# A change to a kernel

A Trainium2 kernel in Tile for eight cores. Each change is traced through the code before it is run; then its result is given, and at the end why.

## The inputs

From the reference program:

~~~python
D_MODEL = 1024
BATCH = 1
SEQ = 1024
DEPTH = 2
CHUNK = 64
EPS = 1e-6
NEG_INF = -1e30
RET_HEADS = 4
RET_QK_DIM = 128
RET_V_DIM = 256
ATT_HEADS = 8
ATT_HEAD_DIM = 64
ATT_PAST_CHUNKS = 8
MAX_REL = 128
SGU_BLOCK = 128
SGU_GROUPS = 8
SGU_WIDTH = 2048
FFN_HIDDEN = 2816
CONV_WIDTH = 3
RET_QK_W = RET_HEADS * RET_QK_DIM
RET_V_W = RET_HEADS * RET_V_DIM
ATT_W = ATT_HEADS * ATT_HEAD_DIM
AB_IN_W = 2 * RET_QK_W + 2 * RET_V_W + 3 * ATT_W
AB_OUT_W = RET_V_W + ATT_W
N_EVEN = (DEPTH + 1) // 2
N_ODD = DEPTH // 2
kernel_name = "hybrid_retention_chunkattn_gmlp_convffn"
_first_inputs = setup_float32
_narrow_inputs = setup_float32
~~~

The reference program's inputs, by name, type and shape, before any split over the cores:

~~~text
x: bfloat16 [1, 1024, 1024]
attn_norm_g: bfloat16 [2, 1024]
ffn_norm_g: bfloat16 [2, 1024]
ab_w_in: bfloat16 [1, 1024, 4608]
ab_w_out: bfloat16 [1, 1536, 1024]
ab_rel_bias: bfloat16 [1, 8, 257]
c_w_in: bfloat16 [1, 1024, 4096]
c_ln_g: bfloat16 [1, 2048]
c_ln_b: bfloat16 [1, 2048]
c_w_s: bfloat16 [1, 8, 128, 128]
c_b_s: bfloat16 [1, 8, 128]
c_w_out: bfloat16 [1, 2048, 1024]
ffn_w_up: bfloat16 [2, 1024, 5632]
ffn_conv_w: bfloat16 [2, 3, 5632]
ffn_conv_b: bfloat16 [2, 5632]
ffn_w_down: bfloat16 [2, 2816, 1024]
final_norm_g: bfloat16 [1024]
~~~

## The kernel

This version passes the check below.

~~~python
import ml_dtypes
import numpy as np
from concourse import bass, mybir
from concourse.kernels.custom_comms.operand import get_peer_info
from concourse.libnrt import PhysicalAddress, logical_to_physical_core_id
A = mybir.ActivationFunctionType
ALU = mybir.AluOpType
AX = mybir.AxisListType
BF = mybir.dt.bfloat16
F32 = mybir.dt.float32
G8 = [list(range(8))]
EPS = 1e-6
def input_shard_spec():
    return {}
def _tables():
    bf = ml_dtypes.bfloat16
    out = {}
    eye = np.eye(128, dtype=np.float32)
    rev = eye[:, ::-1]
    i, j = np.arange(128)[:, None], np.arange(128)[None, :]
    wmask = ((j // 64) <= (i // 64)).astype(np.float32)
    out["id"] = eye.astype(bf)
    out["cb"] = np.concatenate([rev, wmask, np.ones((128, 128))], axis=1).astype(bf)
    half = 64
    inv = (1.0 / (10000.0 ** np.linspace(0.0, 1.0, half, dtype=np.float32))).astype(np.float32)
    ang = np.arange(1024, dtype=np.float32)[None, :] * inv[:, None]
    cos = np.cos(ang.astype(np.float64))
    sin = np.sin(ang.astype(np.float64))
    cos = np.concatenate([cos, cos], 0)
    sin = np.concatenate([sin, -sin], 0)
    t = np.arange(1024)
    lg = np.log1p(-np.exp2(-5.0 - np.arange(4)))
    dec = np.exp(lg[:, None] * (t[None, :] - 512))
    cs = np.stack([cos, sin], 1)
    rt = []
    for c in range(8):
        d = dec[c // 2][None, None, :]
        rt.append(cs / d * 128.0 ** -0.5 if c % 2 else cs * d)
    out["rt"] = np.stack(rt).astype(bf)
    pc = np.zeros((8, 128, 128 + 1 + 8), np.float32)
    for c in range(8):
        h = c // 2
        ji, ii = np.arange(128)[:, None], np.arange(128)[None, :]
        pc[c, :, 0:128] = np.where(ii // 64 >= ji // 64, np.exp(lg[h] * (np.abs(ii - ji) - (ii - ji))), 0.0)
        pc[c, :, 128] = (np.arange(128) >= 64) == (c % 2 == 1)
        pc[c, :, 129 + 2 * h : 131 + 2 * h] = 0.5
    out["pc"] = pc
    return out
def kernel(tc, ins, outs):
    from contextlib import ExitStack
    with ExitStack() as es:
        es.enter_context(tc.manual_schedule(engines={mybir.EngineType.SP}))
        _body(tc, ins, outs, es)
def _body(tc, ins, outs, es):
    from contextlib import ExitStack
    nc = tc.nc
    V, S, P, T, Q = nc.vector, nc.scalar, nc.gpsimd, nc.tensor, nc.sync
    out = outs[0]
    tabs = {k: nc.inline_tensor(v, name="tab_" + k) for k, v in _tables().items()}
    pid = Q.partition_id()
    pid2 = pid // 2
    ds = bass.ds
    def dep(frm, to):
        tc.add_manual_dep(frm.ins, to.ins.name, mybir.DependencyInfo(mybir.DependencyClass.Sync, mybir.DependencyReason.DATA), reason="order")
    def core_at(arm, rank):
        core = arm.logical - arm.logical % 8 + rank
        return PhysicalAddress.from_phys(logical_to_physical_core_id(core, arm.node_id_4), node_id=arm.node_id_4)
    sb = lambda name, bufs: es.enter_context(tc.sbuf_pool(name=name, bufs=bufs))
    const = sb("const", 1)
    wd = sb("wd", 5)
    wi = sb("wi", 2)
    act1 = sb("act1", 1)
    act2 = sb("act2", 2)
    small = sb("small", 4)
    dram = es.enter_context(tc.tile_pool(name="dram", bufs=1, space=bass.MemoryType.DRAM))
    abes = ExitStack()
    psT = abes.enter_context(tc.psum_pool(name="psT", bufs=4))
    psA = abes.enter_context(tc.psum_pool(name="psA", bufs=2))
    ab1 = abes.enter_context(tc.sbuf_pool(name="ab1", bufs=1))
    ab2 = abes.enter_context(tc.sbuf_pool(name="ab2", bufs=2))
    def mm2():
        return psA.tile([128, 1024], F32, name="mm", tag="mm")
    def trp():
        return psT.tile([128, 1024], BF, name="tr", tag="tr")
    xo = const.tile([128, 1024], BF, name="xo")
    Q.dma_start(out=xo[:], in_=ins["x"][0, ds(pid * 128, 128), :])
    ident_ = const.tile([128, 128], BF, name="ident_")
    Q.dma_start(out=ident_[:], in_=tabs["id"][:, :])
    ident = ident_[:]
    gb0 = ab2.tile([128, 1024], BF, name="gb0", tag="rt1")
    Q.dma_start(out=gb0[:], in_=ins["attn_norm_g"][0, :].partition_broadcast(128))
    cb = const.tile([128, 384], BF, name="cb")
    rev, wmask, ones = (cb[:, 128 * a : 128 * a + 128] for a in range(3))
    identf = const.tile([128, 128], F32, name="identf")
    P.tensor_copy(identf[:], ident)
    amask = const.tile([128, 640], BF, name="amask")
    P.memset(amask[:], 0.0)
    P.memset(amask[64:128, 0:64], 1e30)
    P.memset(amask[0:64, 576:640], 1e30)
    extd = dram.tile([1, 384], BF, name="extd")
    Q.dma_start(out=extd[0:1, 0:257], in_=ins["ab_rel_bias"][0, ds(pid, 1), :])
    win = ins["ab_w_in"][0].rearrange("(a p) f -> p a f", p=128)
    wab = wi.tile([128, 8, 576], BF, name="wab", tag="wi")
    rtab = ab1.tile([128, 2, 1024], BF, name="rtab")
    pc = const.tile([128, 137], F32, name="pc")
    def lw(off, base, mul, w):
        return Q.dma_start(out=wab[:, :, off : off + w], in_=win[:, :, ds(mul + base, w)])
    lw(0, 0, (pid % 2) * 512 + pid2 * 128, 128)
    wsrc = const.tile([128, 512], BF, name="wsrc")
    P.memset(wsrc[:], 0.0)
    def warm(n):
        t = psT.tile([128, 512], F32, name="warm", tag="tr")
        for _ in range(n):
            T.matmul(t[:], wsrc[:, 0:128], wsrc[:], start=True, stop=True)
    half_ = const.tile([128, 8], F32, name="half_")
    P.memset(half_[:], -0.5)
    ss = small.tile([128, 1], F32, name="ss")
    junk0 = ab2.tile([128, 1024], BF, name="junk0", tag="rt2")
    S.activation(junk0[:], xo[:], A.Square, scale=1.0 / 32.0, accum_out=ss[:])
    hb0 = ab2.tile([128, 1024], BF, name="hb0", tag="xs")
    V.tensor_tensor(out=hb0[:], in0=xo[:], in1=gb0[:], op=ALU.mult)
    s2 = small.tile([128, 1], F32, name="s2")
    V.tensor_scalar(out=s2[:], in0=ss[:], scalar1=EPS, scalar2=None, op0=ALU.add)
    rs = small.tile([128, 1], F32, name="rs")
    P.tensor_tensor(out=rs[:], in0=s2[:], in1=half_[:, 0:1], op=ALU.pow)
    xs = ab2.tile([128, 1024], BF, name="xs", tag="xs")
    hq = [act1.tile([128, 8, 4, 128], BF, name=f"hTab{c}", tag=f"hT{c}") for c in range(2)]
    hk = lambda k: hq[k // 4][:, :, k % 4, :]
    with tc.collective(replica_groups=G8, shared_outs=[t[:] for t in hq], sems=3) as cc:
        for i, (k0, nk) in enumerate(((0, 2), (2, 2), (4, 4))):
            sl = slice(128 * k0, 128 * (k0 + nk))
            V.tensor_scalar(out=xs[:, sl], in0=hb0[:, sl], scalar1=rs[:], scalar2=None, op0=ALU.mult)
            pt = trp()
            for k in range(nk):
                T.transpose(pt[:, 128 * k : 128 * k + 128], xs[:, 128 * (k0 + k) : 128 * (k0 + k) + 128], ident)
            m = ab1.tile([128, nk, 128], BF, name=f"m0{i}")
            src, dst = pt[:, 0 : 128 * nk], m[:].rearrange("p k f -> p (k f)")
            mi = V.tensor_copy(dst, src) if i != 1 else S.activation(dst, src, A.Copy)
            land = hq[k0 // 4][:, :, k0 % 4 : k0 % 4 + nk, :]
            inc = cc.remote_dma_broadcast_einops(land, m[:], remote_sem=cc.sems[i], repeat="R p k f -> S p R k f")
            cc.wait_inc(cc.sems[i], inc, acquire=[land])
    m_c1 = mi
    dep(lw(128, 3072, pid * 64, 64), m_c1)
    lw(192, 3584, pid * 64, 64)
    last = extd[0:1, 256:257]
    Q.dma_start(out=extd[0:1, 257:384], in_=bass.AP(last.tensor, last.offset, [[0, 127], [1, 1]]))
    Q.dma_start(out=rtab[:], in_=tabs["rt"][ds(pid, 1), :, :, :].rearrange("a p t f -> (a p) t f"))
    lw(256, 1024, pid * 128, 128)
    lw(384, 4096, pid * 64, 64)
    lw(448, 2048, pid * 128, 128)
    Q.dma_start(out=pc[:], in_=tabs["pc"][ds(pid, 1), :, :].rearrange("a p f -> (a p) f"))
    mpr, mcol, sel = pc[:, 0:128], pc[:, 128:129], pc[:, 129:137]
    Q.dma_start(out=cb[:], in_=tabs["cb"][:, :])
    hank = ab1.tile([128, 256], BF, name="hank")
    base = extd[0:1, 1:257]
    Q.dma_start(out=hank[:], in_=bass.AP(base.tensor, base.offset, [[1, 128], [1, 256]]))
    b256 = const.tile([128, 1], BF, name="b256")
    Q.dma_start(out=b256[:], in_=bass.AP(base.tensor, base.offset + 255, [[0, 128], [1, 1]]))
    cwr = const.tile([16, 352], BF, name="cwr")
    for gu in range(2):
        Q.dma_start(out=cwr[8 * gu : 8 * gu + 6, :],
                    in_=ins["ffn_conv_w"].rearrange("l t f -> (l t) f")[:, ds(pid * 352 + 2816 * gu, 352)])
        Q.dma_start(out=cwr[8 * gu + 6 : 8 * gu + 8, :], in_=ins["ffn_conv_b"][:, ds(pid * 352 + 2816 * gu, 352)])
    wsr = const.tile([128, 128], BF, name="wsr")
    Q.dma_start(out=wsr[:], in_=ins["c_w_s"][0, ds(pid, 1), :, :].rearrange("a p f -> (a p) f"))
    bsb = const.tile([128, 128], BF, name="bsb")
    Q.dma_start(out=bsb[:], in_=ins["c_b_s"][0, ds(pid, 1), :].to_broadcast([128, 128]))
    lnr = const.tile([4, 128], BF, name="lnr")
    for k, nm in enumerate(("c_ln_g", "c_ln_b")):
        Q.dma_start(out=lnr[2 * k : 2 * k + 2, :], in_=ins[nm][0, ds(pid * 256, 256)].rearrange("(a p) -> a p", p=128))
    bulk = []
    def bl(d, gate=None):
        if len(bulk) >= 3:
            dep(d, bulk[-3])
        if gate is not None:
            dep(d, gate)
        bulk.append(d)
    def load_wd(src_fn, kt, kp=128, gate=None):
        t = wd.tile([128, 8, 1024], BF, name="wd", tag="wd")
        for r in range(kt):
            bl(Q.dma_start(out=t[:kp, r, :], in_=src_fn(r)), gate)
        return t
    def load_up(l, gate=None):
        t = wi.tile([128, 8, 704], BF, name="wup", tag="wi")
        src = ins["ffn_w_up"][l].rearrange("(a p) f -> p a f", p=128)
        for a in range(0, 8, 4):
            for gu in range(2):
                bl(Q.dma_start(out=t[:, a : a + 4, 352 * gu : 352 * gu + 352],
                               in_=src[:, a : a + 4, ds(pid * 352 + 2816 * gu, 352)]), gate)
        return t
    def load_down(l, ft, gate=None):
        src = ins["ffn_w_down"][l].rearrange("(r q) d -> q r d", q=352)
        m = 128 if ft < 2 else 96
        return load_wd(lambda r: src[128 * ft : 128 * ft + m, r, :], 8, m, gate)
    def load_gain(k, nm, l, pool):
        t = pool.tile([128, 1024], BF, name=f"gbc{k}")
        src = ins[nm][l, :] if l is not None else ins[nm][:]
        bl(Q.dma_start(out=t[:], in_=src.partition_broadcast(128)))
        return t
    wos = ins["ab_w_out"][0].rearrange("(a p) d -> p a d", p=128)
    wo = [load_wd(lambda r: wos[:, r, :], 8), load_wd(lambda r: wos[:, 8 + r, :], 4)]
    gbc = [load_gain(0, "ffn_norm_g", 0, const)]
    wu0 = load_up(0)
    wdn0 = [load_down(0, 0), load_down(0, 1)]
    msab = ExitStack()
    msab.enter_context(tc.manual_schedule(engines={mybir.EngineType.PE, mybir.EngineType.Activation, mybir.EngineType.DVE}))
    warm(8)
    rab = lambda k, hf: hk(k)[:, 4 * hf : 4 * hf + 4, :]
    pqk = mm2()
    pps = [(pqk[:, 0:512], pqk[:, 512:1024]), tuple(psT.tile([128, 512], F32, name="pq", tag="tr")[:] for _ in range(2))]
    def pj(i, k0, k1):
        for hf in range(2):
            for k in range(k0, k1):
                T.matmul(pps[i][hf], wab[:, k, 128 * i : 128 * i + 128], rab(k, hf), start=k == 0, stop=k == 7)
    pj(0, 0, 2)
    warm(4)
    pj(0, 2, 4)
    warm(2)
    pj(0, 4, 8)
    raw = ab2.tile([128, 1024], BF, name="raw", tag="xs")
    for hf in range(2):
        S.activation(raw[:, 512 * hf : 512 * hf + 512], pps[0][hf], A.Copy)
    t1 = ab2.tile([128, 1024], BF, name="rt1", tag="rt1")
    V.tensor_tensor(out=t1[:], in0=raw[:], in1=rtab[:, 0, :], op=ALU.mult)
    t2 = ab2.tile([128, 1024], BF, name="rt2", tag="rt2")
    V.tensor_tensor(out=t2[0:64, :], in0=raw[64:128, :], in1=rtab[64:128, 1, :], op=ALU.mult)
    V.tensor_tensor(out=t2[64:128, :], in0=raw[0:64, :], in1=rtab[0:64, 1, :], op=ALU.mult)
    mine = ab1.tile([128, 1024], BF, name="mine")
    V.tensor_tensor(out=mine[:], in0=t1[:], in1=t2[:], op=ALU.add)
    qk = ab1.tile([128, 2, 1024], BF, name="qk")
    mva = act1.tile([128, 8, 8, 2], F32, name="mva", tag="mva")
    ccs = ExitStack()
    cq = ccs.enter_context(tc.collective(replica_groups=G8, shared_outs=[qk[:], mva[:]], sems=2))
    for arm in tc.SwitchCoreId([mybir.EngineType.Pool], n=128):
        rank = arm.logical % 8
        n = 0
        for r in (rank ^ 1, rank):
            peer = core_at(arm, r)
            to = get_peer_info(arm.pa, peer)
            cq.remote_dma(qk[:, rank % 2, :], mine[:], remote_sem=cq.sems[0], pid=to.peer_pid, routing_id=to.peer_routing_id, dma_engine_mask=to.peer_dma_mask)
            n += bin(get_peer_info(peer, arm.pa).peer_dma_mask).count("1")
        cq.wait_inc(cq.sems[0], n, acquire=[qk[:]])
    qT, kT = qk[:, 0, :], qk[:, 1, :]
    pj(1, 0, 8)
    qb = ab1.tile([64, 1024], BF, name="qb")
    kb = ab1.tile([64, 1024], BF, name="kb")
    for hf in range(2):
        sl = slice(512 * hf, 512 * hf + 512)
        S.activation(qb[:, sl], pps[1][hf][0:64, :], A.Copy, scale=-0.125)
        V.tensor_copy(kb[:, sl], pps[1][hf][64:128, :])
    bias = ab1.tile([128, 640], F32, name="bias")
    def make_bias():
        hp = psT.tile([128, 256], F32, name="hp", tag="tr")
        for b in range(2):
            T.matmul(hp[:, 128 * (1 - b) : 128 * (1 - b) + 128], hank[:, 128 * b : 128 * b + 128], rev, start=True, stop=True)
        nb256 = const.tile([128, 1], F32, name="nb256")
        V.tensor_scalar(out=nb256[:], in0=b256[:], scalar1=-1.0, scalar2=None, op0=ALU.mult)
        V.tensor_scalar(out=bias[:, 0:384], in0=amask[:, 0:384], scalar1=nb256[:], scalar2=None, op0=ALU.add)
        V.tensor_tensor(out=bias[:, 384:640], in0=amask[:, 384:640], in1=hp[:, 0:256], op=ALU.subtract)
    vv = ab1.tile([128, 8, 193], BF, name="vv")
    P.memset(vv[:, :, 192:193], 1.0)
    sg = ab1.tile([128, 8, 128], BF, name="sg")
    live = {}
    def vP(n):
        ps = psT.tile([128, 320], F32, name="vg", tag="tr")
        for k in range(8):
            T.matmul(ps[:], hk(k)[:, n, :], wab[:, k, 256:576], start=k == 0, stop=k == 7)
        live["v", n] = ps
    def vE(n):
        ps = live.pop(("v", n))
        th = ab2.tile([128, 128], BF, name="th")
        S.activation(th[:], ps[:, 192:320], A.Tanh, scale=0.5)
        S.activation(vv[:, n, 0:192], ps[:, 0:192], A.Copy)
        V.scalar_tensor_tensor(out=sg[:, n, :], in0=th[:], scalar=1.0, in1=ps[:, 192:320], op0=ALU.add, op1=ALU.mult)
    rsb = ab1.tile([128, 8, 128], F32, name="rsb", tag="rtab")
    mv = ab1.tile([128, 8, 2], F32, name="mv")
    stS = ab1.tile([128, 128], BF, name="stS")
    km = ab1.tile([128, 4, 128], BF, name="km")
    def rS(hh, p):
        J = 4 * hh + 2 * p
        ps = mm2()
        t = ab2.tile([128, 2, 512], BF, name=f"st{p}", tag=f"st{p}")
        for b in range(2):
            w = (4 - 2 * p - b) * 128
            jj = 128 * (J + b)
            T.matmul(ps[:, 512 * b : 512 * b + w], kT[:, jj : jj + 128], qT[:, jj : jj + w], start=True, stop=True)
        pv = ps[:].rearrange("p (b f) -> p b f", b=2)
        V.tensor_tensor(out=t[:, :, 0:128], in0=pv[:, :, 0:128], in1=mpr.unsqueeze(1).to_broadcast([128, 2, 128]), op=ALU.mult)
        for b in range(2):
            w = (4 - 2 * p - b) * 128
            if w > 128:
                S.activation(t[:, b, 128:w], pv[:, b, 128:w], A.Copy)
        live["s", hh, p] = t
    def rO(hh):
        rp = psT.tile([128, 512], F32, name="rp", tag="tr")
        st = [live.pop(("s", hh, p)) for p in range(2)]
        for i in range(4):
            I = 4 * hh + i
            o = rp[:, 128 * i : 128 * i + 128]
            if hh:
                T.matmul(o, qT[:, 128 * I : 128 * I + 128], stS[:], start=True, stop=False)
            for j in range(i + 1):
                T.matmul(o, st[j // 2][:, j % 2, 128 * (i - j) : 128 * (i - j) + 128], vv[:, 4 * hh + j, 0:128],
                         start=j == 0 and hh == 0, stop=j == i)
        live["r", hh] = rp
    def rB(hh):
        rp = live.pop(("r", hh))
        b6 = small.tile([128, 4, 6], F32, name="b6")
        for i in range(4):
            V.bn_stats(out=b6[:, i, :], in_=rp[:, 128 * i : 128 * i + 128])
        for i in range(4):
            V.bn_aggr(out=mv[:, 4 * hh + i, :], in_=b6[:, i, :])
        S.activation(rsb[:, 4 * hh : 4 * hh + 4, :].rearrange("p n f -> p (n f)"), rp[:], A.Copy)
    def sT():
        pt = trp()
        for j in range(4):
            T.transpose(pt[:, 128 * j : 128 * j + 128], kT[:, 128 * j : 128 * j + 128], ident)
        V.tensor_copy(km[:].rearrange("p n f -> p (n f)"), pt[:, 0:512])
    def sS():
        so = psT.tile([128, 128], F32, name="so", tag="tr")
        for j in range(4):
            T.matmul(so[:], km[:, j, :], vv[:, j, 0:128], start=j == 0, stop=j == 3)
        V.tensor_copy(stS[:], so[:])
    ob = ab1.tile([128, 8, 128], BF, name="ob")
    def geo(I):
        J0 = max(0, I - 4)
        nk = I - J0 + 1
        return J0, nk, 128 * nk
    def aS(I):
        J0, nk, w = geo(I)
        ps = mm2()
        for s in range(0, w, 512):
            n = min(512, w - s)
            T.matmul(ps[:, s : s + n], qb[:, 128 * I : 128 * I + 128], kb[:, 128 * J0 + s : 128 * J0 + s + n], start=True, stop=True)
        live["S", I] = ps
    def aM(I):
        J0, nk, w = geo(I)
        ps = live.pop(("S", I))
        ssb = ab2.tile([128, 640], F32, name="ssb")
        mn = small.tile([128, 1], F32, name="mn")
        V.tensor_tensor_reduce(out=ssb[:, 0:w], in0=ps[:, 0:w], in1=bias[:, 640 - w : 640], scale=1.0, scalar=3.0e38,
                               op0=ALU.add, op1=ALU.min, accum_out=mn[:])
        pe = ab2.tile([128, 640], BF, name="pe", tag="rt1")
        S.activation(pe[:, 0:w], ssb[:, 0:w], A.Exp, scale=-1.0, bias=mn[:])
        live["P", I] = pe
    def aT(I):
        J0, nk, w = geo(I)
        pe = live.pop(("P", I))
        pt = trp()
        for j in range(nk):
            T.transpose(pt[:, 128 * j : 128 * j + 128], pe[:, 128 * j : 128 * j + 128], ident)
        live["T", I] = pt
    def aC(I):
        J0, nk, w = geo(I)
        pt = live.pop(("T", I))
        pT = ab2.tile([128, 640], BF, name="pT", tag="rt2")
        V.tensor_copy(pT[:, 0:w], pt[:, 0:w])
        live["C", I] = pT
    def aV(I):
        J0, nk, w = geo(I)
        pT = live.pop(("C", I))
        ov = psT.tile([128, 65], F32, name="ov", tag="tr")
        for j in range(nk):
            T.matmul(ov[:], pT[:, 128 * j : 128 * j + 128], vv[:, J0 + j, 128:193], start=j == 0, stop=j == nk - 1)
        live["V", I] = ov
    def aE(I):
        ov = live.pop(("V", I))
        rc = small.tile([128, 1], F32, name="rc")
        V.reciprocal(rc[:], ov[:, 64:65])
        S.activation(ob[:, I, :].rearrange("p (a b) -> p a b", a=2), ov[:, 0:64].unsqueeze(1).to_broadcast([128, 2, 64]), A.Copy, scale=rc[:])
    yb = act2.tile([128, 8, 128], BF, name="yb", tag="y")
    def aY(h4):
        pt = trp()
        for n in range(4):
            T.transpose(pt[:, 128 * n : 128 * n + 128], ob[:, 4 * h4 + n, :], ident)
        dst = yb[:, 4 * h4 : 4 * h4 + 4, :].rearrange("p n f -> p (n f)")
        if h4:
            V.tensor_scalar(out=dst, in0=pt[:, 0:512], scalar1=mcol, scalar2=None, op0=ALU.mult)
        else:
            S.activation(dst, pt[:, 0:512], A.Copy, scale=mcol)
    def stats():
        sq = small.tile([128, 8], F32, name="sq")
        V.tensor_tensor(out=sq[:], in0=mv[:, :, 0], in1=mv[:, :, 0], op=ALU.mult)
        V.tensor_tensor(out=mv[:, :, 1], in0=mv[:, :, 1], in1=sq[:], op=ALU.add)
        inc = cq.remote_dma_broadcast_einops(mva[:], mv[:], remote_sem=cq.sems[1], repeat="R p n t -> S p R n t")
        cq.wait_inc(cq.sems[1], inc, acquire=[mva[:]])
        ccs.close()
    def inv_std(me):
        var = small.tile([128, 8], F32, name="var")
        rr = small.tile([128, 8], F32, name="rr")
        V.tensor_tensor(out=var[:], in0=me[:, :, 0], in1=me[:, :, 0], op=ALU.mult)
        V.tensor_tensor(out=var[:], in0=me[:, :, 1], in1=var[:], op=ALU.subtract)
        V.tensor_scalar(out=var[:], in0=var[:], scalar1=0.0, scalar2=EPS, op0=ALU.max, op1=ALU.add)
        for c in (slice(0, 4), slice(4, 8)):
            P.tensor_tensor(out=rr[:, c], in0=var[:, c], in1=half_[:, c], op=ALU.pow)
        return rr
    def neg_mr(me, rr, hs=slice(0, 8)):
        nmr = small.tile([128, hs.stop - hs.start], F32, name="nmr")
        V.scalar_tensor_tensor(out=nmr[:], in0=me[:, hs, 0], scalar=-1.0, in1=rr[:, hs], op0=ALU.mult, op1=ALU.mult)
        return nmr
    vP(0); vP(1); make_bias(); vE(0); aS(0); vE(1); aS(1); aM(0); aM(1)
    vP(2); aS(2); vE(2); aM(2); vP(3); aT(0); aC(0); vE(3); rS(0, 0); aT(1); aC(1); aV(0); aE(0)
    vP(4); vE(4); rS(0, 1); aV(1); aE(1); aS(3); sT(); aM(3); vP(5); vE(5); rO(0); sS(); rB(0); aT(2); aC(2)
    vP(6); vE(6); aV(2); rS(1, 0); aE(2); aT(3); rS(1, 1); aC(3); vP(7); vE(7); aV(3); aE(3); rO(1); rB(1); stats()
    aS(4); aM(4); aS(5); aY(0); aM(5); aS(6); aT(4); aM(6); aC(4)
    me = small.tile([128, 8, 2], F32, name="me")
    ws = act1.tile([128, 8, 8, 2], F32, name="ws")
    V.tensor_tensor(out=ws[:].rearrange("p r n t -> p r (n t)"), in0=mva[:].rearrange("p r n t -> p r (n t)"),
                    in1=sel.unsqueeze(2).to_broadcast([128, 8, 16]), op=ALU.mult)
    V.tensor_reduce(out=me[:].rearrange("p n t -> p (n t)"), in_=ws[:].rearrange("p r n t -> p (n t) r"), axis=AX.X, op=ALU.add)
    rr = inv_std(me)
    ra = ab1.tile([128, 8, 128], BF, name="ra", tag="mine")
    ya = act2.tile([128, 8, 128], BF, name="ya", tag="y")
    def norm_half(h4):
        hs = slice(4 * h4, 4 * h4 + 4)
        nmr = neg_mr(me, rr, hs)
        for n in range(4 * h4, 4 * h4 + 4):
            if n % 2:
                S.activation(ra[:, n, :], rsb[:, n, :], A.Identity, scale=rr[:, n : n + 1], bias=nmr[:, n % 4 : n % 4 + 1])
            else:
                V.tensor_scalar(out=ra[:, n, :], in0=rsb[:, n, :], scalar1=me[:, n, 0:1], scalar2=rr[:, n : n + 1], op0=ALU.subtract, op1=ALU.mult)
    def gate_half(h4):
        hs = slice(4 * h4, 4 * h4 + 4)
        V.tensor_tensor(out=ra[:, hs, :], in0=ra[:, hs, :], in1=sg[:, hs, :], op=ALU.mult)
    def ya_half(h4):
        hs = slice(4 * h4, 4 * h4 + 4)
        pt = trp()
        for n in range(4):
            T.transpose(pt[:, 128 * n : 128 * n + 128], ra[:, 4 * h4 + n, :], ident)
        S.activation(ya[:, hs, :].rearrange("p n f -> p (n f)"), pt[:, 0:512], A.Copy, scale=0.5)
    yar = act1.tile([128, 8, 128], BF, name="yar", tag="yr0")
    ybr = act1.tile([128, 8, 128], BF, name="ybr", tag="yr1")
    yb4 = act1.tile([128, 4, 128], BF, name="yb4")
    aS(7); aV(4); aT(5); aM(7); aE(4); aC(5); aT(6); aC(6); norm_half(0); aV(5); aV(6); aT(7); aE(5); aE(6); aC(7); gate_half(0); norm_half(1)
    aV(7); aE(7); gate_half(1); ya_half(0); aY(1)
    with tc.collective(replica_groups=G8, shared_outs=[yar[:], ybr[:]], sems=2) as cc:
        inc = cc.remote_dma_broadcast_einops(ybr[:], yb[:], remote_sem=cc.sems[0], rearrange="R p S f -> S p R f")
        cc.wait_inc(cc.sems[0], inc, acquire=[ybr[:]])
        ya_half(1)
        cw = []
        for ft in range(3):
            m = 128 if ft < 2 else 96
            pt = trp()
            T.transpose(pt[:m, 0:16], cwr[:, 128 * ft : 128 * ft + m], ident[0:16, 0:16])
            t = const.tile([128, 16], F32, name=f"cw{ft}")
            V.tensor_copy(t[:m, :], pt[:m, 0:16])
            cw.append(t)
        wm = const.tile([128, 128], BF, name="wm")
        V.tensor_tensor(out=wm[:], in0=wsr[:], in1=wmask, op=ALU.mult)
        pt = trp()
        T.transpose(pt[:, 0:128], wm[:], ident)
        T.transpose(pt[:, 128:132], lnr[:], ident[0:4, 0:4])
        wT = const.tile([128, 128], BF, name="wT")
        V.tensor_copy(wT[:], pt[:, 0:128])
        lnc = const.tile([128, 4], F32, name="lnc")
        V.tensor_copy(lnc[:], pt[:, 128:132])
        rw = psT.tile([128, 128], F32, name="rw", tag="tr")
        T.matmul(rw[:], ones, wT[:], start=True, stop=True)
        bt = []
        for c in range(2):
            t = const.tile([128, 128], F32, name=f"bt{c}")
            V.scalar_tensor_tensor(out=t[:], in0=rw[:], scalar=lnc[:, 2 + c : 3 + c], in1=bsb[:], op0=ALU.mult, op1=ALU.add)
            bt.append(t)
        warm(6)
        inc = cc.remote_dma_broadcast_einops(yar[:], ya[:], remote_sem=cc.sems[1], rearrange="R p S f -> S p R f")
        cc.wait_inc(cc.sems[1], inc, acquire=[yar[:]])
    ybv = ybr[:].rearrange("p (a b) f -> p a b f", b=2)
    V.tensor_tensor(out=yb4[:], in0=ybv[:, :, 0, :], in1=ybv[:, :, 1, :], op=ALU.add)
    msab.close()
    abes.close()
    psT = es.enter_context(tc.psum_pool(name="psT2", bufs=2, reuse_waits="tile"))
    ps1 = es.enter_context(tc.psum_pool(name="ps1", bufs=6, reuse_waits="tile"))
    def trp():
        return psT.tile([128, 1024], BF, name="tr", tag="tr")
    ff1 = es.enter_context(tc.sbuf_pool(name="ff1", bufs=1, reuse_waits="tile"))
    ff2 = es.enter_context(tc.sbuf_pool(name="ff2", bufs=2, reuse_waits="tile"))
    ff3 = es.enter_context(tc.sbuf_pool(name="ff3", bufs=3, reuse_waits="tile"))
    hres = act1.tile([128, 1024], F32, name="hres")
    def mm1():
        return ps1.tile([128, 512], F32, name="m1", tag="m1")
    ENG = {mybir.EngineType.PE, mybir.EngineType.Activation, mybir.EngineType.DVE}
    def down(pieces):
        ps = [mm1(), mm1()]
        n = len(pieces)
        order = [(i, 0) for i in range(n - 1)] + [(i, 1) for i in range(n - 2)] + [(n - 1, 0)]
        order += [(i, 1) for i in range(max(n - 2, 0), n)]
        first, last = {}, {}
        for i, c in order:
            first.setdefault(c, i)
            last[c] = i
        head, tail = [], []
        for j, (i, c) in enumerate(order):
            y, w, kts, kp = pieces[i]
            for k in range(kts):
                (tail if j > order.index((n - 1, 0)) else head).append(
                    (ps[c], y[:kp, k, :], w[:kp, k, 512 * c : 512 * c + 512], first[c] == i and k == 0, last[c] == i and k == kts - 1))
        return ps, head, tail
    def run(mms):
        for o, l, r, st, sp in mms:
            T.matmul(o[:], l, r, start=st, stop=sp)
    def down_norm_gather(pieces, hold, g, tag):
        ms_ = ExitStack()
        ms_.enter_context(tc.manual_schedule(engines=ENG))
        hn = hres
        hT = [act1.tile([128, 8, 4, 128], BF, name=f"hT{c}{tag}", tag=f"hT{c}") for c in range(2)]
        rb = act1.tile([128, 8, 132], F32, name=f"rb{tag}", tag="rb")
        ssq = small.tile([128, 2], F32, name="ssq")
        pay = ff2.tile([128, 132], F32, name="pay")
        P.memset(pay[:, 128:132], 0.0)
        ps, head, tail = down(pieces)
        hbs = {}
        def pre(c):
            sl = slice(512 * c, 512 * c + 512)
            V.tensor_tensor(out=hn[:, sl], in0=ps[c][:], in1=hold[:, sl], op=ALU.add)
            hb = ff2.tile([128, 512], BF, name="hb")
            V.tensor_tensor(out=hb[:], in0=hn[:, sl], in1=g[:, sl], op=ALU.mult)
            junk = ff2.tile([128, 1024], BF, name="junk")
            S.activation(junk[:, 0:512], hn[:, sl], A.Square, scale=1.0 / 32.0, accum_out=ssq[:, c : c + 1])
            hbs[c] = hb
        def send(c):
            hb = hbs[c]
            pt = trp()
            for k in range(4):
                T.transpose(pt[:, 128 * k : 128 * k + 128], hb[:, 128 * k : 128 * k + 128], ident)
            m = ff2.tile([128, 4, 128], BF, name="m")
            if c:
                V.tensor_copy(m[:].rearrange("p k f -> p (k f)"), pt[:, 0:512])
            else:
                S.activation(m[:].rearrange("p k f -> p (k f)"), pt[:, 0:512], A.Copy)
            inc = cc.remote_dma_broadcast_einops(hT[c][:], m[:], remote_sem=cc.sems[c], repeat="R p k f -> S p R k f")
            cc.wait_inc(cc.sems[c], inc, acquire=[hT[c][:]])
        with tc.collective(replica_groups=G8, shared_outs=[hT[0][:], hT[1][:], rb[:]], sems=3) as cc:
            run(head)
            pre(0)
            run(tail[:7])
            send(0)
            run(tail[7:])
            pre(1)
            warm(4)
            ms = small.tile([128, 1], F32, name="ms")
            V.tensor_scalar(out=ms[:], in0=ssq[:, 0:1], scalar1=ssq[:, 1:2], scalar2=EPS, op0=ALU.add, op1=ALU.add)
            P.tensor_tensor(out=pay[:, 128:129], in0=ms[:], in1=half_[:, 0:1], op=ALU.pow)
            send(1)
            rbc = ff2.tile([128, 128], F32, name="rbc")
            V.tensor_copy(rbc[:], pay[:, 128:129].to_broadcast([128, 128]))
            rps = psT.tile([128, 128], F32, name="rps", tag="tr")
            T.matmul(rps[:], rbc[:], identf[:], start=True, stop=True)
            V.tensor_copy(pay[:, 0:128], rps[:])
            inc = cc.remote_dma_broadcast_einops(rb[:], pay[:], remote_sem=cc.sems[2], repeat="R p f -> S p R f")
            cc.wait_inc(cc.sems[2], inc, acquire=[rb[:]])
        ms_.close()
        return hn, hT, rb
    def ffn(l, hT, rb, w, wdn, loads=None):
        rhs = lambda k, hf: hT[k // 4][:, 4 * hf : 4 * hf + 4, k % 4, :]
        yr = [act1.tile([128, 8, 128], BF, name=f"yr{ft}", tag=f"yr{ft}") for ft in range(3)]
        with tc.collective(replica_groups=G8, shared_outs=[t[:] for t in yr], sems=3) as cc:
            for ft in range(3):
                m = 128 if ft < 2 else 96
                cps = [[mm1(), mm1()], [mm1(), mm1()]]
                for kh in range(2):
                    for gu in range(2):
                        for hf in range(2):
                            for k in range(4 * kh, 4 * kh + 4):
                                mi = T.matmul(cps[gu][hf][:m, :], w[:, k, 352 * gu + 128 * ft : 352 * gu + 128 * ft + m], rhs(k, hf),
                                         start=k == 0, stop=k == 7)
                res = []
                for gu in range(2):
                    z = ff3.tile([128, 1026], BF, name="z")
                    P.memset(z[:m, 0:2], 0.0)
                    for hf in range(2):
                        zi = V.tensor_tensor(out=z[:m, 2 + 512 * hf : 514 + 512 * hf].rearrange("p (a b) -> p a b", a=4),
                                             in0=cps[gu][hf][:m, :].rearrange("p (a b) -> p a b", a=4),
                                             in1=rb[:m, 4 * hf : 4 * hf + 4, 0:128], op=ALU.mult)
                        if loads is not None:
                            loads(zi)
                            loads = None
                    col = lambda i: cw[ft][:m, 8 * gu + i : 8 * gu + i + 1]
                    t1 = ff2.tile([128, 1024], BF, name="t1")
                    S.activation(t1[:m, :], z[:m, 1:1025], A.Identity, scale=col(3 * l + 1), bias=col(6 + l))
                    t0 = ff2.tile([128, 1024], BF, name="t0")
                    V.tensor_scalar(out=t0[:m, :], in0=z[:m, 0:1024], scalar1=col(3 * l), scalar2=None, op0=ALU.mult)
                    t2 = ff2.tile([128, 1024], BF, name="t2")
                    V.tensor_scalar(out=t2[:m, :], in0=z[:m, 2:1026], scalar1=col(3 * l + 2), scalar2=None, op0=ALU.mult)
                    V.tensor_tensor(out=t0[:m, :], in0=t0[:m, :], in1=t2[:m, :], op=ALU.add)
                    cv = ff3.tile([128, 1024], BF, name="cv")
                    V.tensor_tensor(out=cv[:m, :], in0=t0[:m, :], in1=t1[:m, :], op=ALU.add)
                    res.append(cv)
                gl = ff2.tile([128, 1024], BF, name="gl")
                S.activation(gl[:m, :], res[0][:m, :], A.Gelu_apprx_tanh)
                y = act2.tile([128, 8, 128], BF, name="yf", tag="y")
                V.tensor_tensor(out=y[:m].rearrange("p n f -> p (n f)"), in0=gl[:m, :], in1=res[1][:m, :], op=ALU.mult)
                inc = cc.remote_dma_broadcast_einops(yr[ft][:m], y[:m], remote_sem=cc.sems[ft], rearrange="R p S f -> S p R f")
                cc.wait_inc(cc.sems[ft], inc, acquire=[yr[ft][:m]])
        wdn = wdn() if callable(wdn) else wdn
        return [(yr[ft], wdn[ft], 8, 128 if ft < 2 else 96) for ft in range(3)]
    h, hT, rb = down_norm_gather([(yb4, wo[1], 4, 128), (yar, wo[0], 8, 128)], xo, gbc[0], "a")
    def loads_f0(gate):
        wdn0.append(load_down(0, 2, gate))
        for k, (nm, l) in enumerate((("attn_norm_g", 1), ("ffn_norm_g", 1), ("final_norm_g", None))):
            gbc.append(load_gain(k + 1, nm, l, ff1))
        wc = wi.tile([128, 8, 704], BF, name="wc", tag="wi")
        csrc = ins["c_w_in"][0].rearrange("(a p) f -> p a f", p=128)
        for vu, base in ((0, 2048), (1, 0)):
            bl(Q.dma_start(out=wc[:, :, 256 * vu : 256 * vu + 256], in_=csrc[:, :, ds(pid * 256 + base, 256)]))
        cos_ = ins["c_w_out"][0].rearrange("(r c p) d -> p c r d", p=128, c=2)
        wco = [load_wd(lambda r, c=c: cos_[:, c, r, :], 8) for c in range(2)]
        return wc, wco
    l1 = []
    pieces = ffn(0, hT, rb, wu0, wdn0, lambda g: l1.extend(loads_f0(g)))
    wc, wco = l1
    h, hT, rb = down_norm_gather(pieces, h, gbc[1], "b")
    vt = ff1.tile([128, 8, 256], BF, name="vt")
    mv2 = ff1.tile([128, 8, 2], F32, name="mv2")
    rhs = lambda k, hf: hT[k // 4][:, 4 * hf : 4 * hf + 4, k % 4, :]
    ms = ExitStack()
    ms.enter_context(tc.manual_schedule(engines=ENG))
    vps = [mm1() for _ in range(4)]
    wu1 = None
    for kh in range(2):
        for n in range(8):
            pv = vps[n // 2][:, 256 * (n % 2) : 256 * (n % 2) + 256]
            for k in range(4 * kh, 4 * kh + 4):
                T.matmul(pv, hT[k // 4][:, n, k % 4, :], wc[:, k, 0:256], start=k == 0 and n % 2 == 0, stop=k == 7 and n % 2 == 1)
    for n in range(8):
        pv = vps[n // 2][:, 256 * (n % 2) : 256 * (n % 2) + 256]
        gi = S.activation(vt[:, n, :], pv, A.Gelu_apprx_tanh, scale=rb[:, n, 128:129])
        if wu1 is None:
            wu1 = load_up(1, gi)
            wdn1 = [load_down(1, ft) for ft in range(3)]
        b6 = small.tile([128, 6], F32, name="b6")
        V.bn_stats(out=b6[:], in_=vt[:, n, :])
        V.bn_aggr(out=mv2[:, n, :], in_=b6[:])
    sq = small.tile([128, 8], F32, name="sq")
    V.tensor_tensor(out=sq[:], in0=mv2[:, :, 0], in1=mv2[:, :, 0], op=ALU.mult)
    V.tensor_tensor(out=mv2[:, :, 1], in0=mv2[:, :, 1], in1=sq[:], op=ALU.add)
    mvb = act1.tile([128, 8, 8, 2], F32, name="mvb", tag="mva")
    with tc.collective(replica_groups=G8, shared_outs=[mvb[:]], sems=1) as cc:
        inc = cc.remote_dma_broadcast_einops(mvb[:], mv2[:], remote_sem=cc.sems[0], repeat="R p n t -> S p R n t")
        cc.wait_inc(cc.sems[0], inc, acquire=[mvb[:]])
    ups = []
    for c in range(2):
        ups.append([mm1(), mm1()])
        for hf in range(2):
            for k in range(8):
                T.matmul(ups[c][hf][:], wc[:, k, 256 + 128 * c : 384 + 128 * c], rhs(k, hf), start=k == 0, stop=k == 7)
    us = []
    def u_evac(c):
        z = ff3.tile([128, 1026], BF, name="z")
        for hf in range(2):
            V.tensor_tensor(out=z[:, 512 * hf : 512 * hf + 512].rearrange("p (a b) -> p a b", a=4),
                            in0=ups[c][hf][:].rearrange("p (a b) -> p a b", a=4),
                            in1=rb[:, 4 * hf : 4 * hf + 4, 0:128], op=ALU.mult)
        u = ff3.tile([128, 1024], BF, name="u", tag="cv")
        S.activation(u[:], z[:, 0:1024], A.Gelu_apprx_tanh)
        us.append(u)
    u_evac(0)
    me = small.tile([128, 8, 2], F32, name="me")
    V.tensor_reduce(out=me[:].rearrange("p n t -> p (n t)"), in_=mvb[:].rearrange("p r n t -> p (n t) r"), axis=AX.X, op=ALU.add)
    V.tensor_scalar(out=me[:], in0=me[:], scalar1=0.125, scalar2=None, op0=ALU.mult)
    rr = inv_std(me)
    u_evac(1)
    nmr = neg_mr(me, rr)
    for n in range(8):
        if n % 2:
            S.activation(vt[:, n, :], vt[:, n, :], A.Identity, scale=rr[:, n : n + 1], bias=nmr[:, n : n + 1])
        else:
            V.tensor_scalar(out=vt[:, n, :], in0=vt[:, n, :], scalar1=me[:, n, 0:1], scalar2=rr[:, n : n + 1], op0=ALU.subtract, op1=ALU.mult)
    yr = [act1.tile([128, 8, 128], BF, name=f"yc{c}", tag=f"yr{c}") for c in range(2)]
    mps = [[mm1(), mm1()] for _ in range(2)]
    for hf in range(2):
        for n in range(4 * hf, 4 * hf + 4):
            for c in range(2):
                T.matmul(mps[c][hf][:, 128 * (n % 4) : 128 * (n % 4) + 128], vt[:, n, 128 * c : 128 * c + 128], wT[:], start=True, stop=True)
    with tc.collective(replica_groups=G8, shared_outs=[t[:] for t in yr], sems=2) as cc:
        ts = [ff2.tile([128, 8, 128], BF, name="mx_", tag="t0") for _ in range(2)]
        ys = [act2.tile([128, 8, 128], BF, name="yc", tag="y") for _ in range(2)]
        for hf in range(2):
            S.activation(ts[1][:, 4 * hf : 4 * hf + 4, :], mps[1][hf][:].rearrange("p (a b) -> p a b", a=4), A.Copy, scale=lnc[:, 1:2])
        for c in range(2):
            t, y = ts[c], ys[c]
            for hf in range(2):
                hs = slice(4 * hf, 4 * hf + 4)
                bc = bt[c][:].unsqueeze(1).to_broadcast([128, 4, 128])
                if c:
                    V.tensor_tensor(out=t[:, hs, :], in0=t[:, hs, :], in1=bc, op=ALU.add)
                else:
                    V.scalar_tensor_tensor(out=t[:, hs, :], in0=mps[c][hf][:].rearrange("p (a b) -> p a b", a=4), scalar=lnc[:, c : c + 1],
                                           in1=bc, op0=ALU.mult, op1=ALU.add)
                V.tensor_tensor(out=y[:, hs, :].rearrange("p n f -> p (n f)"), in0=t[:, hs, :].rearrange("p n f -> p (n f)"),
                                in1=us[c][:, 512 * hf : 512 * hf + 512], op=ALU.mult)
            inc = cc.remote_dma_broadcast_einops(yr[c][:], y[:], remote_sem=cc.sems[c], rearrange="R p S f -> S p R f")
            cc.wait_inc(cc.sems[c], inc, acquire=[yr[c][:]])
    warm(10)
    ms.close()
    h, hT, rb = down_norm_gather([(yr[0], wco[0], 8, 128), (yr[1], wco[1], 8, 128)], h, gbc[2], "c")
    pieces = ffn(1, hT, rb, wu1, wdn1)
    ps, head, tail = down(pieces)
    hn = hres
    ssq = small.tile([128, 3], F32, name="ssq3")
    def fin_sq(i, c, o, w):
        sl = slice(512 * c + o, 512 * c + o + w)
        V.tensor_tensor(out=hn[:, sl], in0=ps[c][:, o : o + w], in1=h[:, sl], op=ALU.add)
        junk = ff2.tile([128, 1024], BF, name="junk")
        S.activation(junk[:, 0:w], hn[:, sl], A.Square, scale=1.0 / 32.0, accum_out=ssq[:, i : i + 1])
    run(head)
    fin_sq(0, 0, 0, 512)
    run(tail)
    fin_sq(1, 1, 0, 256)
    fin_sq(2, 1, 256, 256)
    ms = small.tile([128, 2], F32, name="ms2")
    V.tensor_scalar(out=ms[:, 0:1], in0=ssq[:, 0:1], scalar1=ssq[:, 1:2], scalar2=EPS, op0=ALU.add, op1=ALU.add)
    V.tensor_tensor(out=ms[:, 1:2], in0=ms[:, 0:1], in1=ssq[:, 2:3], op=ALU.add)
    fr = small.tile([128, 1], F32, name="fr")
    P.tensor_tensor(out=fr[:], in0=ms[:, 1:2], in1=half_[:, 0:1], op=ALU.pow)
    NP = 4
    W = 1024 // NP
    land = [act1.tile([128, 2, 8, W], BF, name=f"fin{c}", tag=f"hT{c}") for c in range(2)]
    orows = out[0].rearrange("(r p) d -> p r d", p=128)
    with tc.collective(replica_groups=G8, shared_outs=[t[:] for t in land], sems=NP) as cc:
        for c in range(NP):
            sl = slice(W * c, W * c + W)
            fin = land[c // 2][:, c % 2, :, :]
            fo = ff3.tile([128, W], BF, name=f"fo{c}", tag="fo")
            V.scalar_tensor_tensor(out=fo[:], in0=hn[:, sl], scalar=fr[:], in1=gbc[3][:, sl], op0=ALU.mult, op1=ALU.mult)
            for arm in tc.SwitchCoreId([mybir.EngineType.Pool], n=128):
                rank = arm.logical % 8
                root = core_at(arm, 0)
                if rank:
                    to = get_peer_info(arm.pa, root)
                    cc.remote_dma(fin[:, rank, :], fo[:], remote_sem=cc.sems[c], pid=to.peer_pid, routing_id=to.peer_routing_id, dma_engine_mask=to.peer_dma_mask)
                else:
                    if c == 0:
                        cc.wait_entry_barrier(synchronizes=[t[:] for t in land])
                    n = sum(bin(get_peer_info(core_at(arm, r), root).peer_dma_mask).count("1") for r in range(1, 8))
                    cc.wait_inc(cc.sems[c], n, acquire=[fin])
            with tc.If(pid == 0):
                Q.dma_start(out=orows[:, 0, sl], in_=fo[:])
                Q.dma_start(out=orows[:, 1:8, sl], in_=fin[:, 1:8, :])
~~~

## The check

Each version is built for the chip and then run in the instruction-level simulator with its race detector on. The run must end, and the outputs must be finite and agree with the reference within bounds. A version can fail by a data race, a semaphore race, a deadlock, NaN or inf, wrong values, a read of memory that it has not written, or a refusal by the build. The simulator fills memory that was never written with NaN and refuses most reads of bytes that still belong to an earlier tile. Tile gives a tile its slot at its first write; tiles of one tag take their slots in the order in which the code first writes them, while other ready work may be reordered; a deadlock over slots is found when the kernel is built. The race detector takes semaphore waits and drains, with what follows from them, as order. Queue order serves between TensorE's matmuls and transposes, except in the row-tile case below; on another engine it does not order a compute instruction's write after an earlier compute instruction's read, whatever the distance. It also counts as data races, when nothing orders them, two engines on one PSUM bank and 32-partition quadrant, reads included; two matmuls from different row tiles of one tiling mode into one bank and quadrant; and two Pool instructions in which different Q7 cores both read or both write the same 16 partitions, the cores being counted from each operand's start partition. A wait on an engine's compute instruction covers its earlier compute instructions. Most reads of SBUF or PSUM bytes last written under another tensor's name are refused, padding included.

## Change 1, to the kernel above

~~~diff
--- before.py
+++ after.py
@@ -112,17 +112,13 @@
         t = psT.tile([128, 512], F32, name="warm", tag="tr")
         for _ in range(n):
             T.matmul(t[:], wsrc[:, 0:128], wsrc[:], start=True, stop=True)
-    half_ = const.tile([128, 8], F32, name="half_")
-    P.memset(half_[:], -0.5)
     ss = small.tile([128, 1], F32, name="ss")
     junk0 = ab2.tile([128, 1024], BF, name="junk0", tag="rt2")
     S.activation(junk0[:], xo[:], A.Square, scale=1.0 / 32.0, accum_out=ss[:])
     hb0 = ab2.tile([128, 1024], BF, name="hb0", tag="xs")
     V.tensor_tensor(out=hb0[:], in0=xo[:], in1=gb0[:], op=ALU.mult)
-    s2 = small.tile([128, 1], F32, name="s2")
-    V.tensor_scalar(out=s2[:], in0=ss[:], scalar1=EPS, scalar2=None, op0=ALU.add)
     rs = small.tile([128, 1], F32, name="rs")
-    P.tensor_tensor(out=rs[:], in0=s2[:], in1=half_[:, 0:1], op=ALU.pow)
+    P.tensor_scalar(out=rs[:], in0=ss[:], scalar1=EPS, scalar2=-0.5, op0=ALU.add, op1=ALU.pow)
     xs = ab2.tile([128, 1024], BF, name="xs", tag="xs")
     hq = [act1.tile([128, 8, 4, 128], BF, name=f"hTab{c}", tag=f"hT{c}") for c in range(2)]
     hk = lambda k: hq[k // 4][:, :, k % 4, :]
@@ -389,10 +385,9 @@
         var = small.tile([128, 8], F32, name="var")
         rr = small.tile([128, 8], F32, name="rr")
         V.tensor_tensor(out=var[:], in0=me[:, :, 0], in1=me[:, :, 0], op=ALU.mult)
-        V.tensor_tensor(out=var[:], in0=me[:, :, 1], in1=var[:], op=ALU.subtract)
-        V.tensor_scalar(out=var[:], in0=var[:], scalar1=0.0, scalar2=EPS, op0=ALU.max, op1=ALU.add)
+        V.scalar_tensor_tensor(out=var[:], in0=me[:, :, 1], scalar=EPS, in1=var[:], op0=ALU.add, op1=ALU.subtract)
         for c in (slice(0, 4), slice(4, 8)):
-            P.tensor_tensor(out=rr[:, c], in0=var[:, c], in1=half_[:, c], op=ALU.pow)
+            P.tensor_scalar(out=rr[:, c], in0=var[:, c], scalar1=EPS, scalar2=-0.5, op0=ALU.max, op1=ALU.pow)
         return rr
     def neg_mr(me, rr, hs=slice(0, 8)):
         nmr = small.tile([128, hs.stop - hs.start], F32, name="nmr")
@@ -505,6 +500,7 @@
         hT = [act1.tile([128, 8, 4, 128], BF, name=f"hT{c}{tag}", tag=f"hT{c}") for c in range(2)]
         rb = act1.tile([128, 8, 132], F32, name=f"rb{tag}", tag="rb")
         ssq = small.tile([128, 2], F32, name="ssq")
+        ms = small.tile([128, 1], F32, name="ms")
         pay = ff2.tile([128, 132], F32, name="pay")
         P.memset(pay[:, 128:132], 0.0)
         ps, head, tail = down(pieces)
@@ -517,6 +513,8 @@
             junk = ff2.tile([128, 1024], BF, name="junk")
             S.activation(junk[:, 0:512], hn[:, sl], A.Square, scale=1.0 / 32.0, accum_out=ssq[:, c : c + 1])
             hbs[c] = hb
+            if c == 0:
+                V.tensor_scalar(out=ms[:], in0=ssq[:, 0:1], scalar1=EPS, scalar2=None, op0=ALU.add)
         def send(c):
             hb = hbs[c]
             pt = trp()
@@ -537,9 +535,7 @@
             run(tail[7:])
             pre(1)
             warm(4)
-            ms = small.tile([128, 1], F32, name="ms")
-            V.tensor_scalar(out=ms[:], in0=ssq[:, 0:1], scalar1=ssq[:, 1:2], scalar2=EPS, op0=ALU.add, op1=ALU.add)
-            P.tensor_tensor(out=pay[:, 128:129], in0=ms[:], in1=half_[:, 0:1], op=ALU.pow)
+            P.tensor_scalar(out=pay[:, 128:129], in0=ssq[:, 1:2], scalar1=ms[:], scalar2=-0.5, op0=ALU.add, op1=ALU.pow)
             send(1)
             rbc = ff2.tile([128, 128], F32, name="rbc")
             V.tensor_copy(rbc[:], pay[:, 128:129].to_broadcast([128, 128]))
@@ -697,6 +693,10 @@
     ps, head, tail = down(pieces)
     hn = hres
     ssq = small.tile([128, 3], F32, name="ssq3")
+    hg = ff1.tile([128, 1024], BF, name="hg")
+    fos = ff1.tile([128, 1024], BF, name="fos")
+    def gain(a, b):
+        V.tensor_tensor(out=hg[:, a:b], in0=hn[:, a:b], in1=gbc[3][:, a:b], op=ALU.mult)
     def fin_sq(i, c, o, w):
         sl = slice(512 * c + o, 512 * c + o + w)
         V.tensor_tensor(out=hn[:, sl], in0=ps[c][:, o : o + w], in1=h[:, sl], op=ALU.add)
@@ -704,14 +704,15 @@
         S.activation(junk[:, 0:w], hn[:, sl], A.Square, scale=1.0 / 32.0, accum_out=ssq[:, i : i + 1])
     run(head)
     fin_sq(0, 0, 0, 512)
+    gain(0, 512)
     run(tail)
     fin_sq(1, 1, 0, 256)
     fin_sq(2, 1, 256, 256)
-    ms = small.tile([128, 2], F32, name="ms2")
-    V.tensor_scalar(out=ms[:, 0:1], in0=ssq[:, 0:1], scalar1=ssq[:, 1:2], scalar2=EPS, op0=ALU.add, op1=ALU.add)
-    V.tensor_tensor(out=ms[:, 1:2], in0=ms[:, 0:1], in1=ssq[:, 2:3], op=ALU.add)
+    gain(512, 1024)
+    ms = small.tile([128, 1], F32, name="ms2")
+    V.tensor_scalar(out=ms[:], in0=ssq[:, 0:1], scalar1=ssq[:, 1:2], scalar2=EPS, op0=ALU.add, op1=ALU.add)
     fr = small.tile([128, 1], F32, name="fr")
-    P.tensor_tensor(out=fr[:], in0=ms[:, 1:2], in1=half_[:, 0:1], op=ALU.pow)
+    P.tensor_scalar(out=fr[:], in0=ssq[:, 2:3], scalar1=ms[:], scalar2=-0.5, op0=ALU.add, op1=ALU.pow)
     NP = 4
     W = 1024 // NP
     land = [act1.tile([128, 2, 8, W], BF, name=f"fin{c}", tag=f"hT{c}") for c in range(2)]
@@ -719,20 +720,23 @@
     with tc.collective(replica_groups=G8, shared_outs=[t[:] for t in land], sems=NP) as cc:
         for c in range(NP):
             sl = slice(W * c, W * c + W)
+            V.tensor_scalar(out=fos[:, sl], in0=hg[:, sl], scalar1=fr[:], scalar2=None, op0=ALU.mult)
+        with tc.If(pid == 0):
+            Q.dma_start(out=orows[:, 0, :], in_=fos[:])
+        for c in range(NP):
+            sl = slice(W * c, W * c + W)
             fin = land[c // 2][:, c % 2, :, :]
-            fo = ff3.tile([128, W], BF, name=f"fo{c}", tag="fo")
-            V.scalar_tensor_tensor(out=fo[:], in0=hn[:, sl], scalar=fr[:], in1=gbc[3][:, sl], op0=ALU.mult, op1=ALU.mult)
+            fo = fos[:, sl]
             for arm in tc.SwitchCoreId([mybir.EngineType.Pool], n=128):
                 rank = arm.logical % 8
                 root = core_at(arm, 0)
                 if rank:
                     to = get_peer_info(arm.pa, root)
-                    cc.remote_dma(fin[:, rank, :], fo[:], remote_sem=cc.sems[c], pid=to.peer_pid, routing_id=to.peer_routing_id, dma_engine_mask=to.peer_dma_mask)
+                    cc.remote_dma(fin[:, rank, :], fo, remote_sem=cc.sems[c], pid=to.peer_pid, routing_id=to.peer_routing_id, dma_engine_mask=to.peer_dma_mask)
                 else:
                     if c == 0:
                         cc.wait_entry_barrier(synchronizes=[t[:] for t in land])
                     n = sum(bin(get_peer_info(core_at(arm, r), root).peer_dma_mask).count("1") for r in range(1, 8))
                     cc.wait_inc(cc.sems[c], n, acquire=[fin])
             with tc.If(pid == 0):
-                Q.dma_start(out=orows[:, 0, sl], in_=fo[:])
                 Q.dma_start(out=orows[:, 1:8, sl], in_=fin[:, 1:8, :])
~~~

### Trace

1. Inventory, in diff order.
 - Prologue: the const tile `half_` and its memset go, and so does `s2`. `rs` becomes one Pool `tensor_scalar` (add EPS, pow -0.5) reading `ss`.
 - `inv_std`: two DVE ops become one `scalar_tensor_tensor`. The Pool pow becomes `tensor_scalar` (max EPS, pow -0.5) on two column halves.
 - `down_norm_gather`: `ms` [128,1] is created earlier and written on DVE inside `pre(0)`. Pool reads `ssq[:, 1:2]` with pointer scalar `ms[:]` and writes `pay[:, 128:129]`.
 - Tail: new `hg` and `fos` [128,1024] BF in ff1, a `gain` function, `ms2` narrowed to one column, `fr` by Pool `tensor_scalar`.
 - Output: `fo` (ff3, tag "fo") goes. `fos` is written in four slices, row block 0 leaves in one DMA under a new `If`, and remote DMAs read `fos[:, sl]`.

2. Does a removed name still have a reader? The old uses of `half_` are `rs`, `inv_std`, the `pay` pow and the `fr` pow. All four lines are replaced. `s2` fed only `rs`. The old `ms[:, 1:2]` fed only `fr`. No name is left dangling.

3. Prologue value: old was (ss+EPS)^-0.5 in two instructions, new is `scalar1=EPS, scalar2=-0.5, op0=ALU.add, op1=ALU.pow`, the same formula. `ss` is written by the ScalarE `accum_out=ss[:]` and read on Pool. Tile tracks that read and places the wait. All operands are F32 in SBUF, so the Trainium skill's ban on PSUM operands for GpSimd is not touched.

4. Is Pool `tensor_scalar` with pow legal? The passing code ran pow on Pool as `tensor_tensor`; the two-op `tensor_scalar` form with a pointer and an immediate appeared only on DVE (`scalar1=ssq[:, 1:2], scalar2=EPS`). The Trainium skill does not say whether Pool takes pow in this form. No printed line shows a refusal. This stays a residual risk under H.

5. `inv_std` algebra. After the first op, var = mean². The new op computes (me1 + EPS) - mean², then Pool takes max(., EPS). Old: max(v,0)+EPS. For v≥0 both give v+EPS; for v<0 both give EPS. The operand order is in0 op0 scalar, then op1 in1, so the subtraction has the right sign. `out=var[:]` equals in1 element for element, an exact overlap with no offset, as in the old in-place subtract. The base of the pow is at least EPS, so no NaN arises. Halves 0:4 and 4:8 of `rr` are disjoint columns; both Pool instructions start at partition 0, so each core keeps its own 16 partitions.

6. `down_norm_gather`, order on the manually scheduled DVE. `pre(0)` issues: V hn, V hb, S Square into `ssq[:, 0:1]`, then V `ms` reading `ssq[:, 0:1]`. Could this close a cycle? DVE waits for ACT's Square; that Square needs V's hn, issued earlier on DVE. ACT's preceding work does not need anything after `ms`. PE's `tail[:7]` writes `ps[1]` and needs no DVE result from here. `send(0)` transposes need `hb`, already issued. The chain runs forward only.

7. Then `pre(1)` writes `ssq[:, 1:2]`; c==1 skips the `ms` line. Pool computes (ssq1 + (ssq0+EPS))^-0.5, the old sum reassociated. Who writes `ms` before that read? The `pre(0)` line, certainly earlier in code. The `ms` tag has 4 slots and three calls (a, b, c), so no slot is reused. `pre` captures the function's local `ms`, not the outer ExitStack of the same name, because `ms = small.tile(...)` is assigned in that function. `pay[:, 128:129]` overlaps the Pool memset of 128:132, a write-after-write on Pool that Tile tracks, at the same start partition. The later `rbc` copy and broadcast read it as before.

8. Space. With tiles rounded to 32 bytes: const 11808, wd 81920, wi 22528, act1 32896, act2 4096, small 2304: 155552. FF phase: ff1 gains 6144 + vt 4096 + mv2 64 + hg 2048 + fos 2048 = 14400; ff2 2×13344 = 26688; ff3 3×(2080+2048) = 12384; together 53472. The total is 209024. The ab phase needs about 28000 + 26112, a peak near 209660, already accepted. The new phase stays below that peak and below about 208 KiB. It fits.

9. Tail. `hn = hres`, and `h` is the same tile, so `fin_sq` adds in place. `gain(0, 512)` reads `hn[:, 0:512]` after `fin_sq(0, 0, 0, 512)` wrote it. `gain(512, 1024)` follows both `fin_sq(1...)` at 512:768 and `fin_sq(2...)` at 768:1024. `gbc[3]` is the final gain, appended in `loads_f0`. No read precedes a write. `fr` = (ssq2 + (ssq0+ssq1+EPS))^-0.5, the same three columns as before, each written by its Square.

10. Precision: `hg` rounds hn·g to bf16 before the scale by `fr`, and `fos` rounds again. That adds one relative error of about 2^-9. The other norms already round gain times h to bf16 (`hb`, `hb0`). The check's bounds are not printed; an extra half-ulp of bf16 is unlikely to exceed them.

11. Output loop: slices 0:256, 256:512, 512:768, 768:1024 fill `fos` completely. The `If` DMA moves [128,1024] into `orows[:, 0, :]`, DRAM rows 0-127, disjoint from `orows[:, 1:8, sl]`. It reads all four slices, all written on DVE earlier in code; Tile tracks DVE to SP across the `If`, the dependency the old `fo` read had. After that `fos` is never written, so the remote DMAs have no write-after-read partner. With bufs=1 and one use, there is no slot turnover.

12. Does moving the first `If` ahead of the Pool arms disturb the collective? It touches only `fos` and `out`, not `land`. Non-root ranks send into `fin[:, rank, :]`; on root `wait_entry_barrier` still precedes the first `wait_inc` at c == 0. The counts `n` and `cc.sems[c]` are unchanged, one semaphore per slice. SP on root then waits for each `fin` through `acquire=[fin]`. `fo` is now an AP and is passed without `[:]`, the form the callee got before.

13. Weighing: data flow, slots, space and semaphores all close. What remains is the Pool pow form (H) and the extra bf16 rounding (F), neither shown to fail. The riskiest new access is the Pool read of `ms[:]` as a pointer scalar, closed by the `if c == 0` write in `pre` ahead of it. The forecast is a pass.

Verdict before the run: it passes the check (chance of passing: 83 in 100).

### Result

The version was refused by the build.

~~~text
AssertionError: tensor_scalar on nc.gpsimd: op0=add and op1=pow must each be one of bypass, add, subtract, mult, max, min, is_equal, is_gt, is_ge, is_le, is_lt, the Pool engine's TENSOR_SCALAR op set (neuron-cc: NCC_IXCG966 "Instruction engine check failed (Pool)"; a bit-vector op pair is a Vector-engine-only form there, NCC_IBIR766). not_equal and the bit-vector ops run on nc.vector.tensor_scalar; divide, pow, mod and abs_max on neither engine's tensor_scalar
~~~

## Trying a fix

The message refuses `tensor_scalar on nc.gpsimd` with `op0=add and op1=pow`: the Pool set holds add and max but not pow. The first such line is `rs`, where the change folded the EPS add and the -0.5 power into one instruction. Step 4 left this form open as a risk. The same slip stands at three more places: `rr[:, c]` in `inv_std` with max and pow, `pay[:, 128:129]` and `fr`. The message adds that `tensor_scalar` takes pow on neither engine, so a move to DVE would not help. The repair can take a pow that the passing kernel already had: Pool `tensor_tensor` with `half_` as exponent. So `half_` and its memset return. The add or max stays on Pool as a separate instruction, which keeps the removed DVE work off that queue.

~~~diff
--- before.py
+++ after.py
@@ -113,4 +113,6 @@
         for _ in range(n):
             T.matmul(t[:], wsrc[:, 0:128], wsrc[:], start=True, stop=True)
+    half_ = const.tile([128, 8], F32, name="half_")
+    P.memset(half_[:], -0.5)
     ss = small.tile([128, 1], F32, name="ss")
     junk0 = ab2.tile([128, 1024], BF, name="junk0", tag="rt2")
@@ -119,5 +121,6 @@
     V.tensor_tensor(out=hb0[:], in0=xo[:], in1=gb0[:], op=ALU.mult)
     rs = small.tile([128, 1], F32, name="rs")
-    P.tensor_scalar(out=rs[:], in0=ss[:], scalar1=EPS, scalar2=-0.5, op0=ALU.add, op1=ALU.pow)
+    P.tensor_scalar(out=rs[:], in0=ss[:], scalar1=EPS, scalar2=None, op0=ALU.add)
+    P.tensor_tensor(out=rs[:], in0=rs[:], in1=half_[:, 0:1], op=ALU.pow)
     xs = ab2.tile([128, 1024], BF, name="xs", tag="xs")
     hq = [act1.tile([128, 8, 4, 128], BF, name=f"hTab{c}", tag=f"hT{c}") for c in range(2)]
@@ -388,5 +391,6 @@
         V.scalar_tensor_tensor(out=var[:], in0=me[:, :, 1], scalar=EPS, in1=var[:], op0=ALU.add, op1=ALU.subtract)
         for c in (slice(0, 4), slice(4, 8)):
-            P.tensor_scalar(out=rr[:, c], in0=var[:, c], scalar1=EPS, scalar2=-0.5, op0=ALU.max, op1=ALU.pow)
+            P.tensor_scalar(out=rr[:, c], in0=var[:, c], scalar1=EPS, scalar2=None, op0=ALU.max)
+            P.tensor_tensor(out=rr[:, c], in0=rr[:, c], in1=half_[:, c], op=ALU.pow)
         return rr
     def neg_mr(me, rr, hs=slice(0, 8)):
@@ -536,5 +540,6 @@
             pre(1)
             warm(4)
-            P.tensor_scalar(out=pay[:, 128:129], in0=ssq[:, 1:2], scalar1=ms[:], scalar2=-0.5, op0=ALU.add, op1=ALU.pow)
+            P.tensor_tensor(out=pay[:, 128:129], in0=ssq[:, 1:2], in1=ms[:], op=ALU.add)
+            P.tensor_tensor(out=pay[:, 128:129], in0=pay[:, 128:129], in1=half_[:, 0:1], op=ALU.pow)
             send(1)
             rbc = ff2.tile([128, 128], F32, name="rbc")
@@ -713,5 +718,6 @@
     V.tensor_scalar(out=ms[:], in0=ssq[:, 0:1], scalar1=ssq[:, 1:2], scalar2=EPS, op0=ALU.add, op1=ALU.add)
     fr = small.tile([128, 1], F32, name="fr")
-    P.tensor_scalar(out=fr[:], in0=ssq[:, 2:3], scalar1=ms[:], scalar2=-0.5, op0=ALU.add, op1=ALU.pow)
+    P.tensor_tensor(out=fr[:], in0=ssq[:, 2:3], in1=ms[:], op=ALU.add)
+    P.tensor_tensor(out=fr[:], in0=fr[:], in1=half_[:, 0:1], op=ALU.pow)
     NP = 4
     W = 1024 // NP
~~~

No Pool `tensor_scalar` with pow is left; the remaining two use add or max, both in the printed set. Each new pair works in place on exactly the same bytes from partition 0, and Tile orders the second instruction after the first. `half_` takes 32 bytes per partition, inside the room of step 8. The refusal came before later parts were judged, so the reworked output loop could still hide a fault, though its order looks sound. Chance of passing: 85 in 100.

The patched version passed the check.

The run confirms that the build accepts the split forms and that the outputs stay within bounds; the patched version was not run on a chip. It cures the fault for the check, since no Pool `tensor_scalar` with pow is left. It gives up part of the change: the one-instruction fold at all four sites, and the removal of `half_` and its memset. No single hunk was tested alone.

## Why change 1 failed

The rule that decides the case comes from the builder's message: an op is legal per instruction and per engine, so a pow that Pool runs as `tensor_tensor` need not be legal in its `tensor_scalar`. Before the change these lines were protected because each pow took its exponent from the constant tile `half_` through `P.tensor_tensor`, and the adds and the max ran in DVE instructions of their own.

On a chip. The build refuses this version, so no program exists and nothing reaches a chip.

The trace in hindsight. Step 4 asked the right question, "Is Pool `tensor_scalar` with pow legal?", noted that the passing code ran pow on Pool only as `tensor_tensor`, and then wrote "No printed line shows a refusal." Step 13 carried that as one of two remaining risks, and the verdict put a pass at 83 in 100. Step 13 also named the Pool read of `ms[:]` as the riskiest new access. The message objects to ops and to no operand. The patch reads `ms[:]` as a tensor input of `tensor_tensor`, so the pointer-scalar form on Pool was tested by neither run.

The absence of a printed refusal was taken as weak evidence of permission. The printed code leaned the other way. All four old sites ran pow through `P.tensor_tensor` against `half_`, which served nothing else, while DVE `tensor_scalar` folded `ALU.max` and `ALU.add` into one instruction. A kernel that otherwise fuses freely but pays for a tile to hold -0.5 suggests that the fused form is unavailable.

Step 3 called the new line "the same formula" and tested the order, the memory and the dtype, but not the op set. Step 10's extra bf16 rounding stands unchanged in the patched version, which stayed within the check's bounds.

To carry over. When a change moves an op such as `pow` into another instruction, here from `tensor_tensor` into `tensor_scalar` on Pool, check that op against the op set of that instruction on that engine. A passing kernel that keeps a constant tile only to feed the op is a hint that the folded form is refused.
